# A change to a kernel

A Trainium2 kernel in raw Bass. Each change is traced through the code before it is run; then its result is given, and at the end why.

## The inputs

From the reference program:

~~~python
D_MODEL = 2048
BATCH = 1
SEQ = 256
DEPTH = 1
DEC_BATCH = 8
DEC_SEQ = 8
PAST_LEN = 2048
PAGE_SIZE = 128
DH = 128
H_A = 8
HKV_A = 2
H_IDX = 16
D_IDX = 64
TOPK_IDX = 256
H_B = 8
HKV_B = 2
MOBA_BLOCK = 256
MOBA_TOPK = 3
H_C = 8
DK_C = 128
DV_C = 256
N_BUCKETS = 32
MAX_DIST = 128
D_FF = 5504
CONV_W = 3
EPS = 1e-6
ROPE_BASE = 10000.0
Q_BLOCK_A = 128
Q_BLOCK_B = 16
RET_CHUNK = 128
SPLITS = (H_A * DH, HKV_A * DH, HKV_A * DH, H_IDX * D_IDX, D_IDX, H_IDX,
          H_B * DH, HKV_B * DH, HKV_B * DH,
          H_C * DK_C, H_C * DK_C, H_C * DV_C, H_C * DV_C,
          3 * D_MODEL)
N_IN = sum(SPLITS)
kernel_name = 'hybrid_dsa_moba_retention_convffn_step'
_drawn_inputs = setup_inputs
def setup_inputs(seed: int = 0) -> dict:
    key = jax.random.key(seed)
    ks = jax.random.split(key, 32)
    n_pages = PAST_LEN // PAGE_SIZE
    n_used = DEC_BATCH * n_pages
    n_pool = n_used + n_used // 4
    def nrm(k, shape, scale):
        return scale * jax.random.normal(k, shape, jnp.float32)
    return {
        'x_prompt': nrm(ks[0], (BATCH, SEQ, D_MODEL), 1.0),
        'x_sample': nrm(ks[1], (DEC_BATCH, DEC_SEQ, D_MODEL), 1.0),
        'cache_a_k': nrm(ks[2], (DEPTH, n_pool, PAGE_SIZE, HKV_A, DH), 1.0),
        'cache_a_v': nrm(ks[3], (DEPTH, n_pool, PAGE_SIZE, HKV_A, DH), 1.0),
        'cache_a_kidx': nrm(ks[4], (DEPTH, n_pool, PAGE_SIZE, D_IDX), 1.0),
        'cache_b_k': nrm(ks[5], (DEPTH, n_pool, PAGE_SIZE, HKV_B, DH), 1.0),
        'cache_b_v': nrm(ks[6], (DEPTH, n_pool, PAGE_SIZE, HKV_B, DH), 1.0),
        'state_ret': nrm(ks[7], (DEPTH, DEC_BATCH, H_C, DK_C, DV_C), 0.1),
        'state_conv': nrm(ks[8], (DEPTH, DEC_BATCH, CONV_W - 1, D_FF), 1.0),
        'page_table': jax.random.permutation(ks[9], n_pool)[:n_used].reshape(DEC_BATCH, n_pages).astype(jnp.int32),
        'rel_bias': nrm(ks[10], (N_BUCKETS, H_A + H_B), 0.1),
        'norm_mix': 1.0 + nrm(ks[11], (DEPTH, D_MODEL), 0.02),
        'w_in': nrm(ks[12], (DEPTH, D_MODEL, N_IN), D_MODEL ** -0.5),
        'ret_gn': 1.0 + nrm(ks[13], (DEPTH, H_C * DV_C), 0.02),
        'w_pa': nrm(ks[14], (DEPTH, H_A * DH, D_MODEL), (H_A * DH) ** -0.5),
        'w_pb': nrm(ks[15], (DEPTH, H_B * DH, D_MODEL), (H_B * DH) ** -0.5),
        'w_pc': nrm(ks[16], (DEPTH, H_C * DV_C, D_MODEL), (H_C * DV_C) ** -0.5),
        'w_out': nrm(ks[17], (DEPTH, D_MODEL, D_MODEL), D_MODEL ** -0.5),
        'norm_ffn': 1.0 + nrm(ks[18], (DEPTH, D_MODEL), 0.02),
        'ffn_up': nrm(ks[19], (DEPTH, D_MODEL, D_FF), D_MODEL ** -0.5),
        'ffn_gate': nrm(ks[20], (DEPTH, D_MODEL, D_FF), D_MODEL ** -0.5),
        'conv_w': nrm(ks[21], (DEPTH, CONV_W, D_FF), CONV_W ** -0.5),
        'conv_b': nrm(ks[22], (DEPTH, D_FF), 0.02),
        'ffn_down': nrm(ks[23], (DEPTH, D_FF, D_MODEL), D_FF ** -0.5),
        'norm_final': 1.0 + nrm(ks[24], (D_MODEL,), 0.02),
    }
def setup_inputs(seed=0):
    import zlib
    import numpy as np
    out = dict(_drawn_inputs(seed))
    spreads = {}
    factors = {'rel_bias': 3.631,
     'ret_gn': 7.763,
     'norm_ffn': 2.829,
     'conv_b': 5.413,
     'norm_final': 22.822,
     'cache_b_k': 3.86,
     'cache_b_v': 3.569,
     'cache_a_k': 2.745}
    for name, (base, spread) in spreads.items():
        noise = np.random.default_rng([zlib.crc32(name.encode()), seed]).standard_normal(out[name].shape)
        drawn = base * np.exp(spread * noise) if base else spread * noise
        out[name] = __import__('jax').numpy.asarray(drawn.astype(out[name].dtype))
    for name, factor in factors.items():
        out[name] = (out[name] * factor).astype(out[name].dtype)
    return out
~~~

## The kernel

This version passes the check below. Parts that the changes do not touch are left out, as marked.

~~~python
from contextlib import ExitStack
import numpy as np
import concourse.bass as bass
from concourse import mybir
ALU = mybir.AluOpType
ACT = mybir.ActivationFunctionType
F32 = mybir.dt.float32
F32R = mybir.dt.float32r
BF16 = mybir.dt.bfloat16
I32 = mybir.dt.int32
AX_X = mybir.AxisListType.X
P = 128
D = 2048
TP, NB, TS = 256, 8, 8
NS = NB * TS
T = TP + NS
KD = D // P
H, HKV, DH, GRP = 8, 2, 128, 4
HI, DI = 16, 64
PAST, PAGE = 2048, 128
NPG = PAST // PAGE
# ... lines 22 to 38 left out
O_A, O_B, O_C = 0, 8, 16
KF1 = 22
KF2 = KF - KF1
NPAIR = NB // 2
K_LOTS = 4
Y_PARTS = ((0, 4), (4, 8), (8, 11), (11, 13))
Y_POOL = (13, KD)
# ... lines 46 to 54 left out
class Unit:
    def __init__(self, job, at, k0, nk):
        self.job, self.at, self.k0, self.nk = job, at, k0, nk
        self.first, self.last = k0 == 0, k0 + nk == job.k
def all_jobs():
# ... lines 60 to 65 left out
    for h in range(H):
        for i, b in enumerate((B_QC + h, B_KC + h, B_VC + 2 * h, B_VC + 2 * h + 1, B_GC + 2 * h, B_GC + 2 * h + 1)):
            jobs.append(Job("c", 6 * h + i, "w_in", b, "h"))
# ... lines 69 to 73 left out
    jobs += [Job("out", i, "w_out", i, "m") for i in range(KD)]
    for f0, f1 in ((0, KF1), (KF1, KF)):
        for f in range(f0, f1):
            jobs += [Job("up", f, "ffn_up", f, "h2"), Job("gate", f, "ffn_gate", f, "h2")]
        jobs += [Job("d1" if f0 == 0 else "d2", i, "ffn_down", i, "y", k=f1 - f0, wk=f0) for i in range(KD)]
    return jobs
def all_units(jobs):
    units = []
    for at, job in enumerate(jobs):
        parts = -(-job.k // KU)
        ends = [-(-job.k * i // parts) for i in range(parts + 1)]
        units.append([Unit(job, at, a, b - a) for a, b in zip(ends[:-1], ends[1:])])
    out, at = [], 0
    while at < len(jobs):
        turns = jobs[at].turns
        out += [x for some in zip(*units[at:at + turns]) for x in some]
        at += turns
    return out
JOBS = all_jobs()
UNITS = all_units(JOBS)
N_UNITS = len(UNITS)
# ... lines 95 to 101 stand in the diff
class Chain:
    def __init__(self, eng, sem):
        self.eng, self.sem, self.n = eng, sem, 0
    def __call__(self, ins):
        ins.then_inc(self.sem, 1)
        self.n += 1
        self.eng.wait_ge(self.sem, self.n)
def build(nc, a, out):
    ctx = ExitStack()
    with ctx:
        def sem(name):
            return ctx.enter_context(nc.semaphore(name))
        o_scr = nc.dram_tensor("o_scr", [32, P, T], F32).ap()
        r_scr = nc.dram_tensor("r_scr", [16, RVEC], F32).ap()
        rr_scr = nc.dram_tensor("rr_scr", [16, 16, RVEC], F32).ap()
        w_scr = nc.dram_tensor("w_scr", [HI, NS], F32).ap()
        sig_scr = nc.dram_tensor("sig_scr", [48, P, T], F32).ap()
        ps = ctx.enter_context(nc.psum_tensor("ps", [P, 8, 512], F32))
        bank = [ps[:, i, :] for i in range(8)]
        base = -(-nc.sbuf_base // 32) * 32
        slab = (nc.sbuf_usable_end - base) // 32 * 32 - 64
        ctx.enter_context(nc.sbuf_tensor("slab", [P, slab // 4], F32))
        class Region:
            def __init__(self, start, end):
                self.at, self.end = start, end
                assert base <= start and end <= base + slab, (start - base, end - base, slab)
            def __call__(self, name, shape, dt=F32):
                n = 2 if dt == BF16 else 4
                for x in shape[1:]:
                    n *= x
                t = nc.alloc_sbuf_tensor_at(name, shape, dt, offset=self.at)
                self.at += -(-n // 32) * 32
                assert self.at <= self.end, (name, self.at - base, self.end - base)
                return t
# ... lines 136 to 142 stand in the diff
        w_raw = fix("w_raw", [P, SLOTS, KU * P])
        w_hi = fix("w_hi", [P, SLOTS, KU * P], F32R)
# ... lines 145 to 150 stand in the diff
            return Region(R + start, R + end)
        r0 = at(0, 16704)
        qd = [r0(f"qd{m}", [P, NB, H, TS]) for m in "ab"]
        kvd = [r0(f"kvd{m}", [P, 2 * HKV, NS]) for m in "ab"]
        vnd = [r0(f"vnd{m}", [P, P]) for m in "ab"]
        near = r0("near", [P, 2, 136])
        nearN = r0("nearN", [P, 2, NPAIR * NB, TS])
        ecur = r0("ecur", [P, NPAIR, P], BF16)
        od_at = r0.at - R
        od = [r0(f"od{m}", [P, H, NS]) for m in "ab"]
        stS = r0("stS", [P, 4, 16])
        pn_at = r0.at - R
        pTn = r0("pTn", [P, P])
        pn = r0("pn", [P, P])
        re = at(119360, 119616)
        far = re("far", [P, 2])
        bmask = re("bmask", [P, NPAIR * NB])
        gmask = re("gmask", [P, HKV])
        top8, top8b = re("top8", [P, 8]), re("top8b", [P, 8])
        oP = at(od_at, od_at + 4096)("oP", [P, 4, 2, P])
        rp = at(pn_at, pn_at + 768)
# ... lines 172 to 185 left out
        qi64 = ri("qi64", [P, NPAIR, HI, TS])
# ... lines 187 to 221 left out
        for i in range(2):
            zqk.append(rc(f"zqk{i}", [P, 2, T]))
            zg.append(rc(f"zg{i}", [P, 2, T]))
            zv.append(rc(f"zv{i}", [P, 2, TA]))
# ... lines 226 to 238 left out
        on = rc("on", [P, 3, 256])
        oC = rc("oC", [P, 2, T])
        stC = rc("stC", [P, 2, 4])
        m_f = at(20832, 41312)("m_f", [P, KD, T])
        oc_f = at(20832, 41312)("oc_f", [P, KD, T])
        rg = at(42784, 117600)
        sg = rg("sg", [P, 4, T])
        ring_at = rg.at - R
        kpg = rg("kpg", [P, K_LOTS, 2, 4, HKV, PAGE])
        pr = rg("pr", [P, PAST])
        pT = rg("pT", [P, 2, 4, P])
        vpg = rg("vpg", [P, V_LOTS, 2, 2, 256])
        ro = at(ring_at, 109344)
        oa_hi, oa_lo = ro("oa_hi", [P, 8, T], F32R), ro("oa_lo", [P, 8, T], F32R)
        misc_at = ro.at - R
        ob_hi, ob_lo = ro("ob_hi", [P, 8, T], F32R), ro("ob_lo", [P, 8, T], F32R)
        x1_at = ro.at - R
        x1 = ro("x1", [P, KD, T])
        ost = at(x1_at, x1_at + 20480)("ost", [P, 2, 8, T])
        m_hi = at(0, 20480)("m_hi", [P, KD, T], F32R)
        m_lo = at(ring_at, ring_at + 20480)("m_lo", [P, KD, T], F32R)
        rq = at(109344, 114464)
# ... lines 261 to 268 stand in the diff
        cend = rf("cend", [P, KF, 18])
        ue = rf("ue", [P, 2, 338])
        cv = rf("cv", [P, 2, T])
        yv = rf("yv", [P, 2, T])
        yt = rf("yt", [P, 2, T])
        xg = Region(h_at, h_at + 20480)("xg", [P, KD, T])
        w_arrived = [sem(f"w_arrived{i}") for i in range(SLOTS)]
        w_hi_done, w_lo_done, w_used, bank_free = (sem(n) for n in ("w_hi_done", "w_lo_done", "w_used", "bank_free"))
        act_chain, dve_chain = sem("act_chain"), sem("dve_chain")
        x_arrived = [sem(f"x_arrived{i}") for i in range(4)]
        g_in, ident_in, r_in, idx_in, c_in, pt_in, s_in = (
            sem(n) for n in ("g_in", "ident_in", "r_in", "idx_in", "c_in", "pt_in", "s_in"))
        eps_set, rounded, split, x_sq, x_sqs, n_sum, n_root, n_rstd = (
            sem(n) for n in ("eps_set", "rounded", "split", "x_sq", "x_sqs", "n_sum", "n_root", "n_rstd"))
        r_ps, r_made, r_out, rr_out, near_in = (
            sem(n) for n in ("r_ps", "r_made", "r_out", "rr_out", "near_in"))
        kin_ps, kin_done, wqb_done, wq_out, ki2_in, qodd_in, wcol_in, qi_ready = (
            sem(n) for n in ("kin_ps", "kin_done", "wqb_done", "wq_out", "ki2_in", "qodd_in", "wcol_in", "qi_ready"))
        ip_s, ip_relu, ip_used, dn_s, dn_relu, dn_w, sel_done, m16_done = (
            sem(n) for n in ("ip_s", "ip_relu", "ip_used", "dn_s", "dn_relu", "dn_w", "sel_done", "m16_done"))
        kix_in = [sem(f"kix_in{i}") for i in range(4)]
# ... lines 290 to 313 left out
        oc_in, oab_in, m_done, x1_in, sq_done, sqa_done = (
            sem(n) for n in ("oc_in", "oab_in", "m_done", "x1_in", "sq_done", "sqa_done"))
# ... lines 316 to 319 left out
        NPOOL = a["cache_a_k"].shape[1]
        W = {n: a[n] for n in ("w_in", "w_pa", "w_pb", "w_pc", "w_out", "ffn_up", "ffn_gate", "ffn_down")}
        X = {"h": (h_hi, h_lo), "oc": (h_hi, h_lo), "h2": (h_hi, h_lo), "oa": (oa_hi, oa_lo), "ob": (ob_hi, ob_lo),
             "m": (m_hi, m_lo), "y": (y_hi, y_lo)}
# ... lines 324 to 334 left out
        def pair_of(x):
            return (1, x) if x < NPAIR else (0, x - NPAIR)
        block = ctx.enter_context(nc.Block())
        @block.sync
        def _(sp):
            at = 0
            def transfer(v):
# ... lines 342 to 344 left out
                k0 = x.job.wk + x.k0
                sp.dma_start(w_raw[:, v % SLOTS, 0:x.nk * P], flat(W[x.job.w][x.job.blk][:, k0:k0 + x.nk, :]))\
                    .then_inc(w_arrived[v % SLOTS], 16)
            def dense(n):
                nonlocal at
                for _ in range(n):
                    if at + SP_LEAD < N_UNITS:
                        transfer(at + SP_LEAD)
                    at += 1
            def page_of(b, p):
                i = b * NPG + p
                return sp.value_load(pt_sb[0:1, i:i + 1], min_val=0, max_val=NPOOL - 1)
            def index_pages(i):
                c, p = i // NPAIR, i % NPAIR
                if i >= 4:
                    sp.wait_ge(ix_s, i - 3)
                for j in range(4):
                    page = page_of(p, 4 * c + j)
                    sp.dma_start(kix[0:DI, i % 4, j, :], a["cache_a_kidx"][0][bass.ds(page, 1), :, :]
                                 .rearrange("a p d -> (a p) d")).then_inc(kix_in[i % 4], 16)
            def k_pages(x, i0, i1):
                mx, p = pair_of(x)
                for i in range(i0, i1):
# ... lines 368 to 371 left out
                    page = page_of(2 * p + s, 4 * c + j)
                    sp.dma_start(kpg[:, lot % K_LOTS, s, j], a[("cache_a_k", "cache_b_k")[mx]][0][bass.ds(page, 1)]
# ... lines 374 to 395 left out
                index_pages(i)
                dense(1)
            for h in range(H):
                dense(75 + 12 * h - at - min(h, 1))
                if h == 0:
                    sp.wait_ge(pl_evac, 16)
                sp.wait_ge(c_qk, h)
                sp.wait_ge(bank_free, done("c", 6 * h + 1))
                for a0, b0 in ((0, DI), (DI, 0)):
                    sp.dma_start(zrot[a0:a0 + DI, :, :], zqk[h % 2][b0:b0 + DI, :, :]).then_inc(c_rot, 16)
            dense(78 + 12 * H - 10 - at)
            sp.wait_ge(kv_out[1], 16)
            sp.wait_ge(c_head, H - 1)
            for i in range(0, 16, 2):
                k_pages(0, i, i + 2)
                dense(1)
            dense(3)
            sp.wait_ge(c_head, H)
            sp.wait_ge(state_out[0], 16 * H // 2)
            for i in range(16, 32, 4):
                k_pages(0, i, i + 4)
                if at < S0:
                    dense(1)
            while at < UNIT_END["pb", 15]:
                u, x = UNITS[at], (at - S0) // 12 + 1
                i = (at - S0) % 12
                if x < 2 * NPAIR:
                    k_pages(x, 32 * max(i - 1, 0) // 11, 32 * i // 11)
                if G_END - 2 <= at < G_END + 6 and at % 2 == G_END % 2:
                    gate_back((at - G_END) // 2 + 1)
                dense(1)
                if u.last and u.job.kind in ("pc", "pa", "pb"):
                    n = ("pc", "pa", "pb").index(u.job.kind) * 16 + u.job.n
                    if n >= 1 and n + 3 < 48:
                        gate_back(n + 3)
            dense(N_UNITS - at)
            for g, (k0, k1) in enumerate(Y_PARTS + (Y_POOL,)):
                if g < len(Y_PARTS):
                    sp.wait_ge(y_done, g + 1)
                else:
                    sp.wait_ge(y_pool, 1)
                sp.dma_start(out["y"][:, k0:k1, :], xg[:, k0:k1, :]).then_inc(y_out, 16)
            sp.wait_ge(y_out, 16 * (len(Y_PARTS) + 1))
        @block.gpsimd
        def _(pool):
            nst = [0]
            def load(dst, src, s):
                pool.dma_start(dst, src, allow_slow_non_contiguous=True).then_inc(s, 16)
# ... lines 444 to 448 left out
            load(tabx[0:NBUCK, :], a["rel_bias"], r_in)
            load(onehot[:, :], a["c_onehot"], r_in)
            load(ident[:, :], a["c_ident"], ident_in)
            load(pt_sb[:, :], a["page_table"].rearrange("(o b) n -> o (b n)", o=1), pt_in)
            for dst, n in ((csel, "c_sel"), (causP, "c_causp")):
                load(dst[:, :, :], a[n], idx_in)
            load(causS[:, :], a["c_causs"], idx_in)
            load(bmask[:, :], a["c_bmask"], s_in)
            load(gmask[:, :], a["c_gmask"], s_in)
            load(ecur[:, :, :], a["c_ecur"].bitcast(BF16), s_in)
            load(gffn[:, :], a["norm_ffn"], s_in)
            load(gfin[:, :], a["norm_final"], s_in)
# ... lines 461 to 464 left out
            load(ki2[DI:P, :], zki[0:DI, :], ki2_in)
# ... lines 466 to 469 left out
            load(wcol[:, :], w_scr.rearrange("h (q b) -> (h q) b", b=NB), wcol_in)
            pool.wait_ge(bank_free, done("qi", 7))
            load(qodd[0:DI, :, :], qi[DI:P, :, TP:T], qodd_in)
            load(qodd[DI:P, :, :], qi[0:DI, :, TP:T], qodd_in)
            pool.wait_ge(pt_in, 16)
            for i in range(16):
                c, p = i // NPAIR, i % NPAIR
                if i >= 4:
                    pool.wait_ge(ix_s, i - 3)
                for j in range(4):
                    k = (p + NPAIR) * NPG + 4 * c + j
                    page = pool.value_load(pt_sb[0:1, k:k + 1], min_val=0, max_val=NPOOL - 1)
                    pool.dma_start(kix[DI:P, i % 4, j, :], a["cache_a_kidx"][0][bass.ds(page, 1), :, :]
                                   .rearrange("a p d -> (a p) d")).then_inc(kix_up[i % 4], 16)
            pool.wait_ge(rr_out, 16)
            def load_strip(mx):
                for b in range(8):
                    load(strip[b:P:8, :, :], bass.AP(rr_scr.tensor, mx * H * 16 * RVEC + RD0 - P - b,
# ... lines 488 to 492 left out
            for dst, n in ((cosT, "c_cos"), (sinT, "c_sin"), (tailP, "c_tailp")):
                load(dst[:, :], a[n], c_in)
            for dst, n in ((intraP, "c_intrap"), (crossT, "c_cross"), (tailS, "c_tails"), (decay, "c_decay")):
                load(dst[:, :, :], a[n], c_in)
            load(retgn[:, :], a["ret_gn"], c_in)
# ... lines 498 to 500 left out
            load(intraS[:, :, :], a["c_intras"], c_in)
            for s in range(2):
                load(state[:, s, :, :], state_of(a["state_ret"], s), state_in[s])
            pool.wait_ge(r_out, 16)
            for m in range(2):
                off = m * H * RVEC
                for s in range(2):
                    for q in range(TS):
                        load(near[s * NS + q:(s + 1) * NS:TS, m, :],
                             bass.AP(r_scr.tensor, off + RD0 - PAGE - q, [[RVEC, H], [1, 136]]), near_in)
                    load(far[s * NS:(s + 1) * NS, m:m + 1],
# ... lines 512 to 515 left out
            def prompt(mx):
                for n in range(8):
# ... lines 518 to 523 left out
                    store(o_scr[o:o + 2, :, t * P:(t + 1) * P].rearrange("b p t -> p b t"), oP[:, i % 4, :, :], oP_out[i % 4])
            keys_out(0)
            prompt(0)
            keys_out(1)
            prompt(1)
            for h in range(H):
                s = h % 2
                pool.wait_ge(c_fin, h + 1)
                store(out["ret_p"][0, 0][h], s_fin[:, :], retp_out)
                pool.wait_ge(c_new, h + 1)
                store(state_of(out["ret_s"], h), state[:, s, :, :], state_out[s])
                if h + 2 < H:
                    pool.wait_ge(state_out[s], 16 * (h // 2 + 1))
                    load(state[:, s, :, :], state_of(a["state_ret"], h + 2), state_in[s])
                pool.wait_ge(c_head, h + 1)
                store(o_scr[O_C + 2 * h:O_C + 2 * h + 2].rearrange("b p t -> p b t"), oC[:, :, :], oC_out)
            pool.wait_ge(retp_out, 16 * H)
            pool.wait_ge(state_out[0], 16 * H // 2)
            pool.wait_ge(state_out[1], 16 * H // 2)
            pool.wait_ge(oC_out, 16 * H)
            for x in range(2 * NPAIR):
                mx, p = pair_of(x)
# ... lines 546 to 565 stand in the diff
            for i in range(4):
                pool.wait_ge(oP_out[i], 16 * 4)
            pool.wait_ge(v_used, 16 * NPAIR)
            for m in range(2):
                load(ost[:, m, :, :], o_scr[8 * m:8 * m + 8].rearrange("b p t -> p b t"), oab_in)
            pool.wait_ge(split, BEFORE["oab"] + 2)
            load(x1[:, :, :], a["x"], x1_in)
            pool.wait_ge(w_used, UNIT_END["pb", 15])
            load(cw[:, 0:3, :], a["conv_w"], cw_in)
            load(cw[:, 3, :], a["conv_b"], cw_in)
            load(cst[:, :, :], a["state_conv"], cw_in)
            def add_squares(i, total):
                pool.wait_ge(sq_done, total + 1)
                if i == 0:
                    ins = nc.gpsimd.tensor_copy(sqa[:, :], sq[:, total % 2, :])
                else:
                    ins = nc.gpsimd.tensor_tensor(sqa[:, :], sqa[:, :], sq[:, total % 2, :], ALU.add)
                ins.then_inc(sqa_done, 1)
                pool.wait_ge(sqa_done, total + 1)
            for i in range(KD):
                add_squares(i, i)
# ... lines 587 to 607 left out
            k0, k1 = Y_POOL
            pool.wait_ge(n_rstd, 3)
            pool.wait_ge(xg_done, KD)
            nc.gpsimd.tensor_tensor(xg[:, k0:k1, :], xg[:, k0:k1, :], rstd[:, :].unsqueeze(1).to_broadcast([P, k1 - k0, T]),
# ... lines 612 to 617 left out
        def _(pe):
# ... lines 619 to 621 left out
            def dense(n):
                nonlocal at
                for _ in range(n):
                    x = UNITS[at]
                    job, q = x.job, job_bank(x.at)
                    if x.first:
                        if q in last_in_bank:
                            pe.wait_ge(bank_free, last_in_bank[q] + 1)
                        last_in_bank[q] = x.at
                    news = job.opens or job.second
                    if job.kind == "qi" and news:
                        pe.wait_ge(split, x.k0 + x.nk)
                    elif job.kind == "pc" and job.second:
                        pe.wait_ge(split, BEFORE["oc"] + x.k0 + x.nk)
                    elif job.kind in ("pa", "pb") and job.n == 0:
                        pe.wait_ge(split, BEFORE["oab"] + (1 if job.kind == "pa" else 2))
                    elif job.kind == "out" and news:
                        pe.wait_ge(split, BEFORE["m"] + x.k0 + x.nk)
                    elif job.kind == "up" and job.n == 0:
                        pe.wait_ge(split, BEFORE["h2"] + x.k0 + x.nk)
                    elif job.kind in ("d1", "d2") and news:
                        pe.wait_ge(split, BEFORE["y"] + job.wk + x.k0 + x.nk)
                    pe.wait_ge(w_lo_done, at + 1)
                    s = at % SLOTS
                    xh, xl = X[job.src]
                    for k in range(x.nk):
                        cols = slice(k * P, (k + 1) * P)
                        if job.kind == "ki":
                            pe.wait_ge(split, x.k0 + k + 1)
                        elif job.kind == "pc" and job.opens:
                            pe.wait_ge(split, BEFORE["oc"] + x.k0 + k + 1)
                        for t, (wp, xp) in enumerate(((w_hi, xh), (w_hi, xl), (w_lo, xh))):
                            mm = mmul(bank[q][:, 0:T], wp[:, s, cols], xp[:, x.k0 + k, :],
                                      start=(x.first and k == 0 and t == 0), stop=(x.last and k == x.nk - 1 and t == 2))
                    mm.then_inc(w_used, 1)
                    at += 1
# ... lines 658 to 693 left out
            for b in range(NB):
                g, p = b // NPAIR, b % NPAIR
# ... lines 696 to 703 left out
            for p in range(NPAIR):
                for g in range(2):
                    b = p + NPAIR * g
# ... lines 707 to 711 left out
            for i in range(17):
                if i < 16:
                    p = i % NPAIR
# ... lines 715 to 723 left out
                if i >= 2 and i % 2 == 0:
                    c = (i - 2) // NPAIR
                    pe.wait_ge(ix_relu, 2 * i)
                    if (i - 2) % NPAIR == 0 and c >= 2:
                        pe.wait_ge(sc_done, c)
                    for j in (i - 2, i - 1):
                        p = j % NPAIR
                        for g in range(2):
                            t = 2 * (p % 2) + g
                            mm = mmul(bank[6 + c % 2][32 * t:32 * t + 32, :], wsel[:, p + NPAIR * g, :], rel[:, j % 2, g, :],
# ... lines 734 to 797 left out
            def retention(h):
# ... lines 799 to 828 left out
                for e in range(2):
                    for g in range(NPAIR):
# ... lines 831 to 836 left out
                for e in range(2):
                    for g in range(NPAIR):
# ... lines 839 to 853 left out
            def sample(x):
                mx, p = pair_of(x)
                pe.wait_ge(ot_evac, x)
                for two in range(2):
                    for c in (2 * two, 2 * two + 1):
# ... lines 859 to 863 left out
                        for s in range(2):
                            for g in range(2):
                                rows = slice(64 * s + 32 * g, 64 * s + 32 * g + 32)
                                mm = mmul(bank[2 + c][rows, :], flat(qd[mx][:, 2 * p + s, g * GRP:(g + 1) * GRP, :]),
                                          kpg[:, lot % K_LOTS, s, :, g, :], start=True, stop=True)
                        if mx == 1 and c < 3:
                            mm.then_inc(lg_ps, 1)
                    if two == 1:
                        for s in range(2):
                            for g in range(2):
                                rows = slice(64 * s + 32 * g, 64 * s + 32 * g + 32)
                                mm = mmul(bank[6][rows, 0:P], flat(qd[mx][:, 2 * p + s, g * GRP:(g + 1) * GRP, :]),
                                          flat(kvd[mx][:, 0:HKV, :]), start=True, stop=True)
                    if mx == 0:
                        for c in (2 * two, 2 * two + 1):
                            mm = mmul(bank[2 + c], ecur[:, p, :], m16[:, c * 512:(c + 1) * 512], start=False, stop=True,
                                      skip_group_check=True)
                            if c < 3:
                                mm.then_inc(lg_ps, 1)
                        if two == 1:
                            mm = mmul(bank[6][:, 0:P], ecur[:, p, :],
# ... lines 885 to 891 stand in the diff
                for two in range(3):
                    for c in (2 * two, 2 * two + 1):
                        if c < 4:
                            for j in range(4):
                                mm = turn(bank[2 + c][:, j * P:(j + 1) * P], pr[:, (4 * c + j) * P:(4 * c + j + 1) * P],
                                          ident[:, :])
                            mm.then_inc(t_ps, 1)
                    if two == 1:
                        turn(bank[6][:, P:2 * P], pn[:, :], ident[:, :]).then_inc(t_ps, 1)
                    for j in (2 * two - 2, 2 * two - 1) if two else ():
                        if j % 2:
                            pe.wait_ge(pT_odd, 3 * x + j // 2 + 1)
                        else:
                            pe.wait_ge(pT_even, 2 * x + j // 2 + 1)
                        for i in range(4):
                            lot = 8 * x + 2 * j + i // 2
                            if i % 2 == 0:
                                pe.wait_ge(v_in[lot % V_LOTS], 64 * (lot // V_LOTS + 1))
                            for s in range(2):
                                for g in range(2):
                                    rows = slice(64 * s + 32 * g, 64 * s + 32 * g + 32)
                                    mm = mmul(bank[7][rows, 0:P], pT[:, j % 2, i, rows],
                                              vpg[:, lot % V_LOTS, s, i % 2, g * P:(g + 1) * P],
                                              start=(j == 0 and i == 0), stop=False, skip_group_check=True)
                            if i % 2:
                                mm.then_inc(v_used, 1)
                    if two == 2:
# ... lines 919 to 925 stand in the diff
            dense(S0 - at)
            pe.wait_ge(near_done, 1)
            for x in range(2 * NPAIR):
                if x == NPAIR:
                    pe.wait_ge(m16_done, 1)
                sample(x)
            assert at == S0 + 96, at
            dense(UNIT_END["up", 0] - at)
            pe.wait_ge(sqa_done, KD)
            sums(2, sqa[:, :]).then_inc(n_sum, 1)
            dense(N_UNITS - at)
            pe.wait_ge(sqa_done, 2 * KD - 1)
            pe.wait_ge(sq_done, 2 * KD)
            sums(3, sqa[:, :], sq[:, (2 * KD - 1) % 2, :]).then_inc(n_sum, 1)
        @block.scalar
        def _(act):
            A = Chain(act, act_chain)
            fn = nc.scalar.activation
            at = 0
            hi_at = 0
            def high(v):
# ... lines 947 to 951 left out
            def evacuated(j):
# ... lines 953 to 965 left out
                elif job.kind == "gate":
                    act.wait_ge(bank_free, j + 1)
                    fn(y_hi[:, job.n % KF1, :], yt[:, job.n % 2, :], ACT.Copy).then_inc(rounded, 1)
# ... lines 969 to 986 left out
            def dense(n):
                nonlocal at
                for _ in range(n):
                    if at == G_END:
                        split_c()
                    if at + LEAD < N_UNITS:
                        high(at + LEAD)
                    if at >= 1 and UNITS[at - 1].last:
                        evacuated(UNITS[at - 1].at)
                    if at >= 2 and UNITS[at - 2].last:
                        later(UNITS[at - 2].at)
                    at += 1
            act.dma_start(gmix[:, :], a["norm_mix"]).then_inc(g_in, 16)
            act.wait_ge(eps_set, 1)
            fn(stC[:, 0, 0:1], epsc[:, :], ACT.Copy)
# ... lines 1002 to 1019 left out
            fn(rstd[:, :], bank[2][:, 0:T], ACT.Sqrt, bias=epsc[:, :], scale=1.0 / D).then_inc(n_root, 1)
# ... lines 1021 to 1097 left out
            def retention(h):
                i = h % 2
                dense(1)
                act.wait_ge(c_turned, h + 1)
                fn(flat(vnP[:, :, :]), bank[5], ACT.Copy)
                fn(vnS[:, :], bank[3][:, 0:256], ACT.Copy).then_inc(c_vn, 1)
                act.wait_ge(bank_free, done("c", 6 * h + 5))
                fn(zg[i][:, :, :], zg[i][:, :, :], ACT.Silu).then_inc(c_silu, 1)
                dense(2)
                act.wait_ge(c_s, h + 1)
                fn(s_mid[:, :], bank[4][:, 0:256], ACT.Copy).then_inc(c_mid, 1)
                dense(2)
                act.wait_ge(c_o, h + 1)
                act.wait_ge(c_back, h)
                for c in range(3):
                    src = bank[6][:, c * 256:(c + 1) * 256] if c < 2 else bank[7][:, 0:256]
                    ins = fn(on[:, c, :], src, ACT.Square, accum_out=stC[:, 0, c:c + 1])
                ins.then_inc(c_sq, 1)
                act.wait_ge(c_sq, h + 1)
                fn(stC[:, 0, 0:3], stC[:, 0, 0:3], ACT.Sqrt, bias=epsc[:, :], scale=1.0 / 256).then_inc(c_root, 1)
                dense(7)
            dense(0)
# ... lines 1120 to 1132 stand in the diff
                else:
                    act.wait_ge(state_out[1], 16 * H // 2)
                b4 = flat(ps[:, 2:6, :], "p b n -> p (b n)")
                if mx == 0:
                    fn(pr[:, :], b4, ACT.Exp, bias=stS[:, 1, 0:1], accum_out=stS[:, 2, 0:1])
                    fn(pn[:, :], bank[6][:, 0:P], ACT.Exp, bias=stS[:, 1, 0:1], accum_out=stS[:, 2, 8:9])\
                        .then_inc(ex_done, 1)
                else:
                    for i in range(8):
                        fn(pr[:, i * 256:(i + 1) * 256], b4[:, i * 256:(i + 1) * 256], ACT.Exp,
                           bias=stS[:, 1, i:i + 1], accum_out=stS[:, 2, i:i + 1])
                    fn(pn[:, :], bank[6][:, 0:P], ACT.Exp, bias=stS[:, 1, 8:9], accum_out=stS[:, 2, 8:9])\
                        .then_inc(ex_done, 1)
                dense(2)
                for c in (0, 2):
                    act.wait_ge(t_ps, 5 * x + c + 1)
# ... lines 1149 to 1155 stand in the diff
                dense(1)
            dense(S0 - at)
            for x in range(2 * NPAIR):
                sample(x)
            assert at == S0 + 96, at
            dense(6)
            act.wait_ge(oab_in, 32)
            for m in range(2):
                fn((oa_hi, ob_hi)[m][:, :, :], ost[:, m, :, :], ACT.Copy).then_inc(rounded, 1)
            dense(UNIT_END["up", 0] - at)
            act.wait_ge(n_sum, 2)
            fn(rstd[:, :], bank[2][:, 0:T], ACT.Sqrt, bias=epsc[:, :], scale=1.0 / D).then_inc(n_root, 1)
            dense(N_UNITS - at)
            evacuated(len(JOBS) - 1)
            act.wait_ge(n_sum, 3)
            fn(rstd[:, :], bank[3][:, 0:T], ACT.Sqrt, bias=epsc[:, :], scale=1.0 / D).then_inc(n_root, 1)
        @block.vector
        def _(dve):
            V = Chain(dve, dve_chain)
            tt, stt, ts = nc.vector.tensor_tensor, nc.vector.scalar_tensor_tensor, nc.vector.tensor_scalar
            copy, reduce = nc.vector.tensor_copy, nc.vector.tensor_reduce
# ... lines 1177 to 1259 left out
            def later(j):
# ... lines 1261 to 1283 left out
                elif job.kind == "gate":
                    dve.wait_ge(rounded, BEFORE["y"] + n + 1)
                    i = n % KF1
                    tt(y_lo[:, i, :], yt[:, n % 2, :], y_hi[:, i, :].bitcast(F32), ALU.subtract).then_inc(split, 1)
            def dense(n):
                nonlocal at
                for _ in range(n):
                    if at == G_END:
                        evacuate(UNITS[at - 1].at, at)
                        split_c()
                    if at + LEAD < N_UNITS:
                        low(at + LEAD)
                    if at >= 1 and UNITS[at - 1].last and at != G_END:
                        evacuate(UNITS[at - 1].at, at)
                    if at >= 2 and UNITS[at - 2].last:
                        later(UNITS[at - 2].at)
                    for _ in range(pace):
                        next(behind, None)
                    at += 1
# ... lines 1303 to 1319 left out
            nc.vector.memset(epsc[:, :], EPS)
# ... lines 1321 to 1374 left out
            for i in range(17):
                if i >= 1 and i % NPAIR == 0:
                    c = i // NPAIR - 1
# ... lines 1378 to 1415 left out
            for m in range(2):
                ins = tt(nearN[:, m, :, :], near[:, m, P:P + TS].unsqueeze(1).to_broadcast([P, NPAIR * NB, TS]),
                         bmask[:, :].unsqueeze(2).to_broadcast([P, NPAIR * NB, TS]), ALU.add)
# ... lines 1419 to 1422 left out
            def turned(h):
# ... lines 1424 to 1433 left out
                for e in range(2):
                    ins = tt(parity(qxE[:, e, :], e), parity(qkr[:, 0, TP:TA], e),
                             crossT[:, h, 0:TS].unsqueeze(1).to_broadcast([P, NPAIR, TS]), ALU.mult)
# ... lines 1437 to 1491 left out
            pace = 1
            assert at == 174, at
            def split_c():
                for k in range(KD):
                    dve.wait_ge(rounded, BEFORE["oc"] + k + 1)
                    tt(h_lo[:, k, :], oc_f[:, k, :], h_hi[:, k, :].bitcast(F32), ALU.subtract).then_inc(split, 1)
            def sample(x):
                mx, p = pair_of(x)
                top, bias, total = stS[:, 0, :], stS[:, 1, :], stS[:, 2, :]
                for c in range(4):
                    dve.wait_ge(lg_ps, 4 * x + c + 1)
                    two = bank[2 + c].rearrange("p (o k) -> p o k", o=2)
                    if mx == 1:
                        V(reduce(stS[:, 3, 2 * c:2 * c + 2], two, AX_X, ALU.add))
                    if c == 3:
                        tt(bank[5][:, 384:512], bank[5][:, 384:512], near[:, mx, 0:P], ALU.add)
                        for g in range(HKV):
                            of = bank[6][:, g * NS:(g + 1) * NS]
                            ins = stt(of, of, gmask[:, g:g + 1], flat(nearN[:, mx, p * NB:(p + 1) * NB, :]), ALU.add, ALU.add)
                        V(ins)
# ... lines 1512 to 1518 stand in the diff
                    V(nc.vector.memset(gate[:, 13:16], NEG))
                    V(nc.vector.max(top8b[:, :], gate))
                    V(nc.vector.match_replace(gate, top8b[:, :], gate, TAKEN))
                    V(ts(gate[:, 0:8], gate[:, 0:8], TAKEN, NEG, ALU.not_equal, ALU.mult))
                    V(tt(top[:, 0:8], top[:, 0:8], gate[:, 0:8], ALU.add))
                V(reduce(top[:, 9:10], top[:, 0:9], AX_X, ALU.max))
                if mx == 1:
                    ts(bias[:, 0:8], stS[:, 3, 0:8], top[:, 9:10], None, ALU.subtract)
                    ts(bias[:, 8:9], top[:, 9:10], -1.0, None, ALU.mult).then_inc(mx_done, 1)
                else:
                    ts(bias[:, 0:1], top[:, 9:10], -1.0, None, ALU.mult).then_inc(mx_done, 1)
                dense(4)
                dve.wait_ge(ex_done, x + 1)
                if mx == 1:
                    V(reduce(total[:, 9:10], total[:, 0:9], AX_X, ALU.add))
                else:
                    V(tt(total[:, 9:10], total[:, 0:1], total[:, 8:9], ALU.add))
                V(nc.vector.reciprocal(total[:, 10:11], total[:, 9:10]))
                for c in (1, 3):
                    dve.wait_ge(t_ps, 5 * x + c + 1)
                    dve.wait_ge(v_used, 8 * x + (4 if c == 3 else 0))
                    copy(flat(pT[:, 1, :, :]), bank[2 + c]).then_inc(pT_odd, 1)
                    if c == 3:
# ... lines 1542 to 1548 stand in the diff
            dense(S0 - at)
            for x in range(2 * NPAIR):
                sample(x)
            assert at == S0 + 96, at
            dense(6)
            for m in range(2):
                dve.wait_ge(rounded, BEFORE["oab"] + m + 1)
                tt((oa_lo, ob_lo)[m][:, :, :], ost[:, m, :, :], (oa_hi, ob_hi)[m][:, :, :].bitcast(F32), ALU.subtract)\
                    .then_inc(split, 1)
            dense(UNIT_END["up", 0] - at)
            V(nc.vector.memset(ue[:, :, 0:2], 0.0))
            dve.wait_ge(n_root, 2)
            nc.vector.reciprocal(rstd[:, :], rstd[:, :]).then_inc(n_rstd, 1)
            dve.wait_ge(cw_in, 48)
            dense(N_UNITS - at)
            evacuate(len(JOBS) - 1, N_UNITS)
            dve.wait_ge(n_root, 3)
            nc.vector.reciprocal(rstd[:, :], rstd[:, :]).then_inc(n_rstd, 1)
            dve.wait_ge(n_rstd, 3)
            dve.wait_ge(xg_done, KD)
            for k0, k1 in Y_PARTS:
                tt(xg[:, k0:k1, :], xg[:, k0:k1, :], rstd[:, :].unsqueeze(1).to_broadcast([P, k1 - k0, T]), ALU.mult)\
                    .then_inc(y_done, 1)
def constants():
# ... lines 1573 to 1607 left out
    srow = 32 * (2 * (r % NPAIR % 2) + r // NPAIR) + TS * (r % NPAIR) + q
# ... lines 1609 to 1611 left out
    c["c_sel"] = ((s32[None, None, :] // TS == np.arange(NB)[None, :, None] % NPAIR)
                  & (s32[None, None, :] % TS == hq[:, None, None])).astype(f)
    half_of, pair = np.arange(P) // NS, np.arange(NPAIR)
    own = 2 * pair[None, :] + half_of[:, None]
    c["c_bmask"] = np.where(own[:, :, None] == np.arange(NB)[None, None, :], 0, NEG).reshape(P, NPAIR * NB).astype(f)
    c["c_gmask"] = np.where(np.arange(P)[:, None] % NS // 32 == np.arange(HKV)[None, :], 0, NEG).astype(f)
    e = (r[:, None, None] == own.T[None, :, :]) & (q[:, None, None] == hq[None, None, :])
    c["c_ecur"] = np.zeros((P, NPAIR, P), np.uint16)
# ... lines 1620 to 1651 left out
def lay_out(r):
# ... lines 1653 to 1656 left out
    for m in "ab":
        v = rows(r["kv_" + m]).reshape(T, 2, HKV, DH)
        kv.append([v[:TP, 0][None, None], v[:TP, 1][None, None],
# ... lines 1660 to 1678 left out
~~~

## The check

Each version is built for the chip and then run in the instruction-level simulator with its race detector on. The run must end, and the outputs must be finite and agree with the reference within bounds. A version can fail by a data race, a semaphore race, a deadlock, NaN or inf, wrong values, a read of memory that it has not written, or a refusal by the build. The simulator fills memory that was never written with NaN and refuses most reads of bytes that still belong to an earlier tile.

## Change 1, to the kernel above

~~~diff
--- before.py
+++ after.py
@@ -95,7 +95,7 @@
 JOB_AT = {(j.kind, j.n): i for i, j in enumerate(JOBS)}
 UNIT_END = {(u.job.kind, u.job.n): i + 1 for i, u in enumerate(UNITS) if u.last}
 G_END = UNIT_END["sig", 47]
-S0 = 178
+S0 = 180
 BEFORE = {"x": 0, "oc": 16, "oab": 32, "m": 34, "h2": 50, "y": 66}
 def done(kind, n):
     return JOB_AT[kind, n] + 1
@@ -136,7 +136,6 @@
         fix = Region(base, base + 93152)
         ident = fix("ident", [P, P])
         ones = fix("ones", [P, P])
-        epsc = fix("epsc", [P, 1])
         gmix, gffn, gfin = fix("gmix", [P, KD]), fix("gffn", [P, KD]), fix("gfin", [P, KD])
         rstd = fix("rstd", [P, T])
         pt_sb = fix("pt_sb", [1, NB * NPG], I32)
@@ -145,6 +144,7 @@
         w_lo = fix("w_lo", [P, SLOTS, KU * P], F32R)
         h_at = fix.at
         h_hi = fix("h_hi", [P, KD, T], F32R)
+        epsc = fix("epsc", [P, 1])
         h_lo = fix("h_lo", [P, KD, T], F32R)
         R = fix.at
         def at(start, end):
@@ -261,8 +261,8 @@
         sq = rq("sq", [P, 2, T])
         sqa = rq("sqa", [P, T])
         term = rq("term", [P, T])
-        rf = at(0, 56320)
-        y_hi, y_lo = rf("y_hi", [P, KF1, T], F32R), rf("y_lo", [P, KF1, T], F32R)
+        y_hi = at(0, 28160)("y_hi", [P, KF1, T], F32R)
+        y_lo = at(28192, 56352)("y_lo", [P, KF1, T], F32R)
         rf = at(misc_at, x1_at)
         cw = rf("cw", [P, 4, KF])
         cst = rf("cst", [P, KF, 16])
@@ -546,20 +546,26 @@
                 if x == NPAIR:
                     pool.wait_ge(ot_evac, NPAIR)
                     store(o_scr[O_B:O_B + H, :, TP:T].rearrange("b p t -> p b t"), od[1][:, :, :], od_out)
-                if x == NPAIR + 2:
+                if x == NPAIR + 1:
                     pool.wait_ge(m16_done, 1)
-                    load(oc_f[:, :, :], o_scr[O_C:O_C + 16].rearrange("b p t -> p b t"), oc_in)
                 for c in range(8):
                     lot = 8 * x + c
+                    pages = []
+                    for s in range(2):
+                        for j in range(2):
+                            k = (2 * p + s) * NPG + 2 * c + j
+                            pages.append(pool.value_load(pt_sb[0:1, k:k + 1], min_val=0, max_val=NPOOL - 1))
                     if lot >= V_LOTS:
                         pool.wait_ge(v_used, lot - V_LOTS + 1)
                     for s in range(2):
                         for j in range(2):
-                            k = (2 * p + s) * NPG + 2 * c + j
-                            page = pool.value_load(pt_sb[0:1, k:k + 1], min_val=0, max_val=NPOOL - 1)
+                            page = pages[2 * s + j]
                             pool.dma_start(vpg[:, lot % V_LOTS, s, j, :], a[("cache_a_v", "cache_b_v")[mx]][0]
                                            [bass.ds(page, 1)].rearrange("a p g d -> (a p) (g d)"))\
                                 .then_inc(v_in[lot % V_LOTS], 16)
+                    if x == NPAIR + 1 and c % 2:
+                        k0 = 2 * (c - 1)
+                        load(oc_f[:, k0:k0 + 4, :], o_scr[O_C + k0:O_C + k0 + 4].rearrange("b p t -> p b t"), oc_in)
             pool.wait_ge(ot_evac, 2 * NPAIR)
             store(o_scr[O_A:O_A + H, :, TP:T].rearrange("b p t -> p b t"), od[0][:, :, :], od_out)
             pool.wait_ge(od_out, 32)
@@ -885,7 +891,7 @@
                                       m16[:, PAST:L].unsqueeze(1).to_broadcast([P, 2 * NB, TS]),
                                       start=False, stop=True, skip_group_check=True)
                     if two == 0:
-                        dense(2)
+                        dense(1)
                 mm.then_inc(lg_ps, 1)
                 dense(4)
                 pe.wait_ge(ex_done, x + 1)
@@ -919,7 +925,7 @@
                         pe.wait_ge(pT_odd, 3 * x + 3)
                         mmul(bank[7][:, 0:P], pTn[:, :], vnd[mx][:, :], start=False, stop=True, skip_group_check=True)\
                             .then_inc(av_done, 1)
-                    dense((1, 2, 2)[two])
+                    dense((1, 4, 1)[two])
                 pe.wait_ge(on_done, x + 1)
                 turn(bank[7][:, P:2 * P], pr[:, 0:P], ident[:, :]).then_inc(ot_ps, 1)
                 dense(1)
@@ -1120,13 +1126,13 @@
             for h in range(H):
                 retention(h)
             def split_c():
-                act.wait_ge(oc_in, 16)
+                act.wait_ge(oc_in, 16 * 4)
                 act.wait_ge(w_used, G_END)
                 for k in range(KD):
                     fn(h_hi[:, k, :], oc_f[:, k, :], ACT.Copy).then_inc(rounded, 1)
             def sample(x):
                 mx, p = pair_of(x)
-                dense(4)
+                dense(3)
                 act.wait_ge(mx_done, x + 1)
                 if x:
                     act.wait_ge(ot_ps, x)
@@ -1149,7 +1155,7 @@
                     act.wait_ge(v_used, 8 * x + c)
                     fn(flat(pT[:, 0, :, :]), bank[2 + c], ACT.Copy).then_inc(pT_even, 1)
                     dense(1)
-                dense(3)
+                dense(4)
                 act.wait_ge(ot_ps, x + 1)
                 fn(od[mx][:, :, 2 * p * TS:(2 * p + 2) * TS].rearrange("p h (b q) -> p b h q", q=TS),
                    bank[7][:, P:2 * P].rearrange("p (b h q) -> p b h q", b=2, h=H), ACT.Copy).then_inc(ot_evac, 1)
@@ -1512,7 +1518,7 @@
                         reduce(top[:, 8:9], bank[6][:, 0:P], AX_X, ALU.max)
                     V(reduce(top[:, 2 * c:2 * c + 2], two, AX_X, ALU.max))
                     if c == 1:
-                        dense(2)
+                        dense(1)
                 if mx == 1:
                     gate = stS[:, 3, :]
                     nc.vector.memset(gate[:, 8:13], -TAKEN)
@@ -1542,7 +1548,7 @@
                         dve.wait_ge(t_ps, 5 * x + 5)
                         copy(pTn[:, :], bank[6][:, P:2 * P]).then_inc(pT_odd, 1)
                     dense(1)
-                dense(2)
+                dense(3)
                 dve.wait_ge(av_done, x + 1)
                 ts(pr[:, 0:P], bank[7][:, 0:P], total[:, 10:11], None, ALU.mult).then_inc(on_done, 1)
                 dense(2)
~~~

### Trace

1. Hunks in order.
 - `S0` goes from 178 to 180. It is read by SP, PE, ACT and DVE.
 - `epsc` moves from before `gmix` to between `h_hi` and `h_lo`.
 - `y_hi` takes 0..28160 and `y_lo` takes 28192..56352 as two separate regions.
 - The Pool's V loop hoists four `value_load`s above the `v_used` wait. The `oc_f` load moves from x = 6 to x = 5, in four pieces, and `oc_in` reaches 64.
 - PE `dense(2)` becomes 1, and `(1, 2, 2)` becomes `(1, 4, 1)`.
 - ACT waits for 16*4, `dense(4)` becomes 3, and `dense(3)` becomes 4.
 - DVE `dense(2)` becomes 1, and the later `dense(2)` becomes 3.

2. Do the units per `sample` still sum to 12? PE: 1 + 4 + (1+4+1) + 1 = 12. ACT: 3 + 2 + 1 + 1 + 4 + 1 = 12. DVE: 1 + 4 + 1 + 1 + 3 + 2 = 12. Eight samples make 96, so `assert at == S0 + 96` holds on each engine. DVE stands at 174 before `dense(S0 - at)`, which is now six units.

3. `epsc`: it is 32 bytes after padding, and `fix` has the same total, so `R` is unchanged. `h_hi` is 16*320*4 = 20480 bytes. `xg` is `Region(h_at, h_at + 20480)`, which ends exactly where `epsc` starts. The last Sqrt reads `epsc` while `xg` is live, without overlap. No printed tensor spans both h buffers.

4. `y_hi`/`y_lo`: 22*320*4 = 28160 bytes each, so 28192 + 28160 = 56352. `ring_at` = 42784 + 5120 = 47904, and `misc_at` = 47904 + 20480 = 68384. The 32 extra bytes stay below `cw`. They lie inside the `oa_hi` and `m_lo` span that `y_lo` already overlapped. The users and lifetimes are the same as before.

5. The `oc_f` load: does it land on bytes still read? The range 20832..41312 was guarded by `pool.wait_ge(m16_done, 1)` before, and the same wait now stands at x = 5. PE waits for `m16_done` before its x = 4, so the semaphore does not depend on x = 5. The source `o_scr[O_C...]` is complete after `pool.wait_ge(oC_out, 16 * H)`. The pieces have k0 = 0, 4, 8, 12 for c = 1, 3, 5, 7, which gives 16 planes and 4*16 = 64. ACT waits for 64, the full count, so all four have landed. `m_f` shares the bytes but comes later. All page registers hold values loaded from `pt_sb`, which is read-only; the order of the loads is harmless.

6. Can the new pacing deadlock around `split_c`? Heads take 12 units each up to 174. If the 48 sig jobs take two units each and follow the c jobs directly, `G_END` = 258, offset 6 of x = 6 (252..263); the job list is partly left out. ACT reaches offset 6 after its c = 2 copy and waits for `w_used` = 258. PE has done 1 + 4 + 1 = 6 units of that sample by the end of two == 0, so the wait is met. DVE reaches offset 6 after its c = 3 copy, which waits for `v_used` 8x+4; PE gives that before its `dense(4)`. DVE then splits behind ACT's `rounded`. DVE has processed 10 units before `av_done`, and PE needs offsets 0..9 before it issues `av_done`. ACT has processed 11 before `ot_ps`, and PE needs 11. No cycle appears.

7. SP also reads `S0`, but its code is not in the diff. Run its counter. `dense(78 + 12 * H - 10 - at)` leaves at = 164. The loop `for i in range(0, 16, 2)` adds 8, giving 172. `dense(3)` gives 175. Then:
 `for i in range(16, 32, 4): k_pages(0, i, i + 4); if at < S0: dense(1)`
 has four trips: i = 16 → 176, i = 20 → 177, i = 24 → 178, i = 28 → 179. With the old S0 = 178 the fourth trip did not advance and at ended at 178 = S0. With 180 it ends at 179, one short.

8. What does the `while` do at 179? `x = (at - S0) // 12 + 1` = (-1)//12 + 1 = -1 + 1 = 0. `i = (at - S0) % 12` = 11. `x < 2 * NPAIR` holds, so `k_pages(0, 32 * 10 // 11, 32 * 11 // 11)` = `k_pages(0, 29, 32)` is issued. Pages 29, 30 and 31 of x = 0 were already issued by `k_pages(0, 28, 32)` in the trip before. After `dense(1)`, at = 180, x = 1, i = 0, and the normal sequence follows: (0,0), (0,2), ... (29,32).

9. What do the three extra DMAs touch? The destination is `kpg[:, lot % K_LOTS, s, j]`. With 32 pages a pair over 4 lots of 8, these are the last three pages of lot 3, slot 3. The lines that compute the indices and wait for a free slot are left out, but lot 3 is the first use of slot 3, so a wait for an earlier tenant has nothing to hold. Between the first and second DMA to those bytes SP issues only weight transfer 178 + SP_LEAD; no printed SP line waits for the K pages to land. The Trainium skill's page on DMA states that two DMAs on the same queue are not ordered in their writes; only the completion semaphore orders them. Thus the two writes race.

10. Reader side. PE's sample 0 reads `kpg[:, lot % K_LOTS, s, :, g, :]` for lot 3 after its arrival wait (in left-out lines). Eight transfers would satisfy it, yet eleven are in flight or done, so the read is also unordered with the repeated writes. From lot 7 on, the slot's count runs three transfers ahead, so the wait can pass while real pages are still in flight. This also makes the semaphore's waits meetable by different increments. The values rewritten for x = 0 are equal, so the first symptom is the unordered access, not a wrong number.

11. Weighing. Sums, space, `oc_f` and pacing close. The stale count in SP's four-trip loop against S0 = 180 is certain on every schedule. It first shows as overlapping unordered writes of `kpg` slot 3, met as soon as the second DMA is issued. The semaphore ambiguity comes with PE's later wait. The forecast is a data race, with a semaphore race as the nearest alternative.

Verdict before the run: it fails with a data race (chance of passing: 5 in 100).

### Result

The version failed with a data race.

~~~text
RaceCondition: Single-core race (core 0)
WRITE(kpg_147) without proper synchronization with prior op WRITE(kpg_147) that updates k_in3 to 96, but this WRITE only waited on k_in3 >= 0. Both are SDMA packets (numbered per (queue, engine) ring, over the whole run, in the order their producers registered them): prior is packets on HWDGE queue of SP (qSPDynamicHW) engines 0,1,2,3,4,5,6,7,8,9,10,11,12,13,14,15 (#297 on engine 0); current is packets on HWDGE queue of SP (qSPDynamicHW) engines 0,1,2,3,4,5,6,7,8,9,10,11,12,13,14,15 (#301 on engine 0): same ring (engine 0), but no packet from #297 up to (not including) #301 carries DMB or WB,  [cut]
Prior Instruction I-1908 :  SP DMACopy out=[dt.float32@kpg_147_set+7424:[[8192, 128], [1, 256]], R64[SP_bcreg0_lo:SP_bcreg0_hi]] in=[dt.float32@in_cache_b_k_set:R[SP_tmp_1906][[256, 128], [1, 256]], R64[SP_bcreg0_lo:SP_bcreg0_hi]] queue=qSPDynamicHW mode=Copy oob_is_err=True cce_op=AluOpType.bypass single_packet=False ant_dge_precooked=True  update:S[k_in3]+=16
Current Instruction I-1952 :  SP DMACopy out=[dt.float32@kpg_147_set+7424:[[8192, 128], [1, 256]], R64[SP_bcreg0_lo:SP_bcreg0_hi]] in=[dt.float32@in_cache_b_k_set:R[SP_tmp_1950][[256, 128], [1, 256]], R64[SP_bcreg0_lo:SP_bcreg0_hi]] queue=qSPDynamicHW mode=Copy oob_is_err=True cce_op=AluOpType.bypass single_packet=False ant_dge_precooked=True  update:S[k_in3]+=16
~~~

## Trying a fix

Steps 7 to 9 found it. kpg_147_set+7424 is slot 3, s = 1, j = 1: page 29, the sixth in the lot, hence k_in3 at 96. I-1952 repeats I-1908. SP must reach S0 before its while; topping up there keeps the page order. The message is cut.

~~~diff
--- before.py
+++ after.py
@@ -417,4 +417,5 @@
                 if at < S0:
                     dense(1)
+            dense(S0 - at)
             while at < UNIT_END["pb", 15]:
                 u, x = UNITS[at], (at - S0) // 12 + 1
~~~

SP now goes from 179 to 180 before the while, so x starts at 1 and i at 0, and each K page is issued once. Transfer 179 + SP_LEAD keeps its place in SP's order; only three DMAs vanish, and each slot's count is again 128 per lot. No new wait appears. What remains is a second fault behind the first: the earlier oc_f load, the shifted y_lo or the new pacing, whose printed users and waits all close. Chance of passing: 85 in 100.

The patched version passed the check.

The pass confirms that SP's missing unit was the fault; the patched version was not run on a chip. `dense(S0 - at)` cures it: page loads of x = 0 are no longer repeated, and no part of the change or overlap is given up. Changing SP's `dense(3)` to `dense(4)` would also reach 180. The mapping of the slot to page 29, and 128 per lot, rest on left-out lines of `k_pages`.

## Why change 1 failed

The Trainium skill's page on DMA decides the case: one queue does not order a later write after an earlier write, and a wait on the first DMA's full completion count does. In the earlier kernel `S0 = 178` made SP's four-trip loop end exactly on S0, so no page was loaded twice.

The repeated write carries equal bytes, but the three extra loads add 48 to the slot's count. If PE's left-out wait counts 128 per lot, as 8 loads of 16 suggest, it could pass on lot 7 with pages missing, so a chip could read stale keys (not run).

The trace in hindsight. Step 8 decided it, building on step 7's count of 179.

Step 9 is false in "SP issues only weight transfer 178 + SP_LEAD" between the two writes: the first loads of pages 30 and 31 also lie between. That makes three DMAs, which fits #297 to #301. The conclusion stands.

Steps 9 and 10 rested on the left-out `k_pages` and PE wait lines; step 6's `G_END` = 258 rested on a partly left-out job list. The result settles the slot and the duplicate write. The semaphore ambiguity of step 10 was not reported by any run; the patched version lacks it, since no load is repeated. Its pass also settles, for the simulator, the pacing, `epsc`, `y_lo` and `oc_f` doubts, since the patch leaves those edits in place.

To carry over. When a schedule constant such as `S0` moves, recount the position at which every engine's loop arrives there, including engines the diff does not touch. A loop guarded by `if at < S0` with a fixed number of trips can stop short and give a negative offset.
